# A change to a kernel

A Trainium2 kernel in raw Bass. Each change is traced through the code before it is run; then its result is given, and at the end why.

## The inputs

From the reference program:

~~~python
D_MODEL = 1024
BATCH = 1
SEQ = 256
DEPTH = 1
POOL_WIDTH = D_MODEL // 2
POOL_WINDOWS = (2, 4, 8, 16)
POOL_GROUPS = len(POOL_WINDOWS)
POOL_GC = POOL_WIDTH // POOL_GROUPS
HEAD_DIM = 64
ATTN_HEADS = (D_MODEL // 2) // HEAD_DIM
ATTN_WIDTH = ATTN_HEADS * HEAD_DIM
MOBA_BLOCK = 256
MOBA_TOPK = 3
QUERY_CHUNK = 64
ROPE_THETA = 500000.0
ROT_DIM = HEAD_DIM // 4
N_BRANCH = 2
IN_WIDTH = 2 * POOL_WIDTH + 4 * ATTN_WIDTH + N_BRANCH * D_MODEL
EPS = 1e-6
DEPTH_2 = 2
CHUNK = 64
Q_BLOCK = 128
N_HEADS_SB = 8
N_HEADS_DIFF = 4
N_HEADS_CHUNK = D_MODEL // HEAD_DIM
D_SB = N_HEADS_SB * HEAD_DIM
D_DIFF = N_HEADS_DIFF * 2 * HEAD_DIM
D_MIX = D_SB + D_DIFF
D_IN_EVEN = 3 * D_SB + 3 * D_DIFF
ROT_DIM_2 = HEAD_DIM // 4
LEFT_CHUNKS = 8
BAND = (LEFT_CHUNKS + 1) * CHUNK
REL_CLIP = 128
N_REL = 2 * REL_CLIP + 1
D_FF_DENSE = 2816
N_EXPERTS = 8
TOP_K = 2
D_FF_EXPERT = 3584
RMS_EPS = 1e-6
N_EVEN = (DEPTH_2 + 1) // 2
N_ODD = DEPTH_2 // 2
F32 = jnp.float32
DEPTH_3 = 2
def setup_inputs(seed=0):
    out = dict(first_inputs(seed))
    for name, value in second_inputs(seed + 1).items():
        if name != "x":
            out[name + "_2"] = value
    for name, value in third_inputs(seed + 2).items():
        if name != "x":
            out[name + "_3"] = value
    return out
def setup_inputs(seed=0):
    import zlib
    import numpy as np
    out = dict(_drawn_inputs(seed))
    spreads = {}
    factors = {'b_ada': 2.69,
     'ev_q_norm_2': 3.016,
     'od_attn_norm_2': 2.671,
     'od_q_norm_2': 3.609,
     'od_k_norm_2': 3.009,
     'nsa_pe_k_3': 64.0,
     'nsa_pe_v_3': 4.875,
     'norm_g_3': 3.029,
     'nsa_w_ck1_3': 4.294,
     'nsa_w_ck2_3': 4.076}
    for name, (base, spread) in spreads.items():
        noise = np.random.default_rng([zlib.crc32(name.encode()), seed]).standard_normal(out[name].shape)
        drawn = base * np.exp(spread * noise) if base else spread * noise
        out[name] = jnp.asarray(drawn.astype(out[name].dtype))
    for name, factor in factors.items():
        out[name] = (out[name] * factor).astype(out[name].dtype)
    return out
~~~

## The kernel

This version passes the check below. Parts that the changes do not touch are left out, as marked.

~~~python
from contextlib import ExitStack
import numpy as np
import concourse.bass as bass
from concourse import mybir
F32 = mybir.dt.float32
F32R = mybir.dt.float32r
BF16 = mybir.dt.bfloat16
I32 = mybir.dt.int32
ALU = mybir.AluOpType
ACT = mybir.ActivationFunctionType
AX = mybir.AxisListType
S = 256
TT = S // 128
D = 1024
KD = D // 128
# ... lines 16 to 19 left out
EPS = 1e-6
# ... lines 21 to 44 left out
SM = {}
# ... lines 46 to 83 left out
def build(nc, t):
    ctx = ExitStack()
    with ctx:
# ... lines 87 to 90 left out
        X = sb("X", [128, TT, D])
# ... lines 92 to 95 left out
        P = sb("P", [128, TT, 5120])
        QT = sb("QT", [128, 8, S])
        KT = sb("KT", [128, 8, S])
        O = sb("O", [128, TT, D])
# ... lines 100 to 105 left out
        half = sb("half", [128, 2])
# ... lines 107 to 116 left out
        stat = sb("stat", [128, 64])
# ... lines 118 to 122 left out
        bank = [ctx.enter_context(nc.psum_tensor(f"bank{b}", [128, 512], F32)) for b in range(8)]
        E = [scr[:, 384 * i:384 * i + 384] for i in range(3)]
        E_KEYS, E_COLS = KT[:, 4:6, :].rearrange("p a s -> p (a s)")[:, 0:384], P[:, 0, 512:896]
# ... lines 126 to 141 left out
        def kcols(w, c0, n, k0=0, nk=KD):
# ... lines 143 to 190 left out
        for f, (c0, n) in enumerate(ff):
# ... lines 192 to 239 left out
        consumed = sem("consumed")
# ... lines 241 to 250 left out
        def parts(n, nk, width):
# ... lines 252 to 269 left out
        class Transposes:
            def __init__(self, items, split=False, banks=(4, 5, 6, 7)):
                self.banks = banks
                self.items, self.n, self.split = items, -(-len(items) // 2), split
                self.b, self.ba, self.bd = base["turn"], base["turn_act"], base["turn_dve"]
                self.na = self.n if split else (self.n + 1) // 2
                self.nd = self.n if split else self.n // 2
                base["turn"] += self.n
                base["turn_act"] += self.na
                base["turn_dve"] += self.nd
# ... lines 280 to 322 left out
        class HeadTransposes:
            def __init__(self, queries, keys):
                self.groups = [(False, *q) for q in queries] + [(True, *k) for k in keys]
                self.n = len(self.groups)
                self.b, self.ba, self.bd = base["turn"], base["turn_act"], base["turn_dve"]
                self.na, self.nd = (self.n + 1) // 2, self.n // 2
                base["turn"] += self.n
                base["turn_act"] += self.na
                base["turn_dve"] += self.nd
            def pe(self, pe, first=0, end=None):
                for i in range(first, self.n if end is None else end):
# ... lines 334 to 336 left out
                    for j, src in enumerate(srcs):
                        for tt in range(TT):
                            at_ = j * S + (1 - tt if key else tt) * 128
                            last = nc.tensor.transpose(bank[4 + i % 4][:, at_:at_ + 128], src(tt), ident[:, :])
                    last.then_inc(turn_ready, 1)
            def act(self, act, first=0, end=None):
                for i in range(first, self.n if end is None else end, 2):
# ... lines 344 to 346 left out
                    nc.scalar.activation(dest, src, ACT.Copy, scale=how).then_inc(turn_act, 1)
            def dve(self, dve, first=0, end=None):
                for i in range(first + 1, self.n if end is None else end, 2):
# ... lines 350 to 359 left out
        def three(out, x, wt, k, start, stop, check=False):
            nc.tensor.matmul(out, x[0], wt[0][:, k, :], start=start, stop=False, skip_group_check=check)
            nc.tensor.matmul(out, x[0], wt[1][:, k, :], start=False, stop=False, skip_group_check=check)
            return nc.tensor.matmul(out, x[1], wt[0][:, k, :], start=False, stop=stop, skip_group_check=check)
        class Project:
            def __init__(self, jobs, lhs, scale=None, narrow=None, tall=None, by_parts=0):
                self.jobs, self.lhs, self.scale, self.by_parts = jobs, lhs, scale, by_parts
                self.narrow, self.tall = narrow, tall
                self.ba = base["proj_act"]
                base["proj_act"] += len(jobs)
            def out(self, c, tt):
                return bank[4 + tt if c == 2 and self.by_parts == 3 else (2 * c + tt) % 4]
            def pe(self, pe, operand, beside={}, late=None):
# ... lines 373 to 375 left out
                for c, part in steps:
                    chunks, width, _, _ = self.jobs[c]
# ... lines 378 to 381 left out
                    n, k0, nk = chunks[part]
                    if (c, part) in beside:
                        beside[c, part]()
                    wt = take(pe, n)
                    if c == self.narrow:
                        self.columns(pe, wt)
                        continue
                    order = [(tt, k) for tt in range(TT) for k in range(nk)]
                    if c == 0:
                        order = [(tt, k) for k in range(nk) for tt in range(TT)]
                    for tt, k in order:
                        if (c, part, tt) in beside and k == 0:
                            beside[c, part, tt]()
                        if late and c == 0 and tt == 0 and k0 + k == 2:
                            late()
                        if c == 0 and tt == 0:
                            operand.wait_tiles(pe, k0 + k + 1)
                        last = three(self.out(c, tt)[:, 0:width], self.lhs(k0 + k, tt), wt, k,
                                     k0 + k == 0, k0 + k == KD - 1, check=True)
                    last.then_inc(consumed, 1)
            def columns(self, pe, wt):
                out = bank[2 * self.narrow % 4][0:self.jobs[self.narrow][1], 0:S]
                for k in range(KD):
                    for j, (wk, x) in enumerate(((wt[0], XTH), (wt[1], XTH), (wt[0], XTL))):
                        last = nc.tensor.matmul(out, wk[:, k, :], x[:, k, :], start=k == 0 and j == 0,
                                                stop=k == KD - 1 and j == 2, skip_group_check=True)
                last.then_inc(consumed, 1)
# ... lines 409 to 425 left out
            def act(self, act, beside={}, during={}):
                for c, (chunks, width, dest, func) in enumerate(self.jobs):
                    split_until(act, beyond(chunks[-1][0], SPLIT - 1))
                    if c in during:
                        during[c]()
                    used(act, chunks[-1][0])
                    if c == self.narrow:
                        nc.scalar.activation(self.tall, bank[2 * c % 4][0:width, 0:S], ACT.Copy).then_inc(tall_set, 1)
# ... lines 434 to 440 left out
                        beside[c]()
            def dve(self, dve, beside={}, during={}):
                for c, (chunks, _, _, _) in enumerate(self.jobs):
                    split_until(dve, beyond(chunks[-1][0], SPLIT - 1))
                    if c in during:
                        during[c]()
                    if c in beside:
                        dve.wait_ge(proj_act, self.ba + c + 1)
                        beside[c]()
# ... lines 450 to 457 stand in the diff
                total = self.chunks[-1][1] + self.chunks[-1][2]
                for n, k0, nk in self.chunks:
                    if late and n == self.chunks[1][0] and not late_k:
                        late()
                    if operand:
# ... lines 463 to 468 stand in the diff
                    if other_tokens and n == self.chunks[0][0]:
                        order = [(k, half, tt) for tt in range(TT) for k in range(nk) for half in range(2)]
                    for k, half, tt in order:
                        if other_tokens and n == self.chunks[0][0] and (k, half, tt) == (0, 0, 1):
                            other_tokens()
                        if late and late_k and n == self.chunks[1][0] and (k, half, tt) == (late_k, 0, 0):
                            late()
                        if closing and k == 0 and PARTS.index((half, tt)) in between:
                            between[PARTS.index((half, tt))]()
                        cut = [x[:, :, half * 512:half * 512 + 512] for x in wt]
                        last = three(self.outs(half, tt)[:, :], self.lhs(k0 + k, tt), cut, k,
                                     first and k0 + k == 0, last_ and k0 + k == total - 1, check=True)
                        if closing and k == nk - 1 and (half, tt) != PARTS[-1]:
                            last.then_inc(self.part_ps, 1)
                    last.then_inc(consumed, 1)
            def early_splits(self, eng):
                split_until(eng, beyond(self.chunks[-1][0], SPLIT - 2))
            def splits(self, eng):
                split_until(eng, beyond(self.chunks[-1][0], SPLIT - 1))
            def wait(self, eng):
                used(eng, self.chunks[-1][0])
        class Attention:
            def __init__(self, units, dv, bias, finish, pe_mask=None, bias_ready=None, fourth=E_COLS, spare_ready=None):
                self.spare_ready = spare_ready
                self.units, self.dv, self.bias, self.finish = units, dv, bias, finish
                self.pe_mask, self.bias_ready = pe_mask, bias_ready
                self.E = E + [fourth]
                self.G = 512 // dv
                self.u, self.g = base["unit"], base["group"]
                base["unit"] += len(units)
                base["group"] += len(units) // self.G
            def score_bank(self, i):
                return bank[(2 if i // 2 == 1 else 4) + i % 2]
            def scores(self, pe, p):
# ... lines 503 to 511 left out
                for t0, (a, n) in enumerate(((0, 128), (128, 256))):
# ... lines 513 to 526 left out
            def weigh(self, pe, j):
# ... lines 528 to 531 left out
                v, p, o = self.units[j][2], PT[j % 2], slice(uu * self.dv, (uu + 1) * self.dv)
# ... lines 533 to 538 left out
            def pe(self, pe, early=None, first=0):
                N = len(self.units) // 2
                for p in range(N + 2):
                    if first <= p < N:
# ... lines 543 to 552 left out
            def act(self, act):
                for i in range(len(self.units)):
# ... lines 555 to 558 left out
                    for t0, (a, n) in enumerate(((0, 128), (128, 256))):
                        e = self.E[i % 4][:, a:a + n]
                        last = nc.scalar.activation(e, e, ACT.Exp, bias=nmax[:, i % 4, t0:t0 + 1], scale=-1.0,
                                                    accum_out=rs[:, g % 2, t0, uu:uu + 1])
                    last.then_inc(exped, 1)
            def highest(self, dve, i):
# ... lines 565 to 569 left out
                for t0, (a, n) in enumerate(((0, 128), (128, 256))):
                    last = nc.vector.tensor_tensor_reduce(out=self.E[i % 4][:, a:a + n], in0=self.score_bank(i)[:, a:a + n],
                                                          in1=self.bias(i, t0), scale=1.0, scalar=3.0e38,
                                                          op0=ALU.add, op1=ALU.min,
                                                          accum_out=nmax[:, i % 4, t0:t0 + 1])
# ... lines 575 to 613 left out
        def pcols(c0, i):
            return [lambda tt, c=c0 + 256 * i + 128 * j: P[:, tt, c:c + 128] for j in range(2)]
        def query_pairs(c0, n, first, scale):
            return [(pcols(c0, i), pair(QT, first // 2 + i), scale) for i in range(n // 2)]
        def key_pairs(c0, n, first):
            return [(pcols(c0, i), pair(KT, first // 2 + i), 1.0) for i in range(n // 2)]
        def head(h, first=0, key=None):
            rows = slice(64 * (h % 2), 64 * (h % 2) + 64)
            return QT[rows, first + h // 2, :], KT[rows, first + (h // 2 if key is None else key), :]
# ... lines 623 to 630 left out
        ss_ready, ms_ready = sem("ss_ready"), sem("ms_ready")
        to_exp, exp_made, roped = sem("to_exp"), sem("exp_made"), sem("roped")
        x_ready, squared, x_half, y_half, x_done, o_copied, out_ps = (
            sem("norm_" + x) for x in ("x", "squared", "half", "y_half", "done", "copied", "out_ps"))
        PARTS = ((0, 0), (0, 1), (1, 0), (1, 1))
# ... lines 636 to 671 left out
        GAIN = KT[:, 4:8, :].rearrange("p k s -> p (k s)")
# ... lines 673 to 675 left out
        def halves_out(chunks, scale=None):
# ... lines 677 to 707 left out
        st_z, st_ln, st_sp, st_r, st_w, st_v, st_done = (sem("st_" + x) for x in ("z", "ln", "sp", "r", "w", "v", "done"))
# ... lines 709 to 748 left out
        P4 = Project([(c_in3[i], 512, pcol(512 * i, 512), ACT.Copy) for i in range(6)], xt, scale=0)
# ... lines 750 to 758 left out
        T5 = Transposes(normed(("od_ffn", 0), X), split=True)
# ... lines 760 to 767 left out
        at_ = [0]
        def pview(n):
            at_[0] += n
            return flatP[:, at_[0] - n:at_[0]]
        MHT = [[x[:, :, :].rearrange("p k s -> p (k s)")[:, 512 * b:512 * b + 512] for x in (HTH, HTL)] for b in range(2)]
        MHID = pview(4 * 512).rearrange("p (a b n) -> p a b n", a=2, b=2)
        MY = pview(D)
# ... lines 775 to 796 left out
        assert at_[0] <= 5120
# ... lines 798 to 805 left out
        rows = nc.dram_tensor("rows", ((TILE_MAX + 1) * 128, D), F32, kind="Internal").ap()
# ... lines 807 to 812 left out
        T6 = Transposes(normed(("norm3", 0), X), split=True)
# ... lines 814 to 816 left out
        P6 = Project([(c_in4[0], 512, pcol(0, 512), ACT.Copy), (c_f, 16, lambda tt: FX[:, tt, :], ACT.Copy)]
                     + [(c_in4[i], 512, pcol(512 * i, 512), ACT.Copy) for i in range(1, 6)]
# ... lines 819 to 825 left out
        def c_bias(i, t0):
            at_ = (4096 if i < 8 else 1024) + 256 * (i % 4)
            return P[:, (i % 8) // 4, at_ + 128 * (1 - t0):at_ + 256]
# ... lines 829 to 841 left out
        T7 = Transposes(normed(("norm3", 8), X), split=True)
        P7 = Project([(c_in5[i], 512, pcol(in5_order[i], 512), ACT.Copy) for i in range(5)]
# ... lines 844 to 879 left out
            return P[:, tt, 4096 + 512 * (g % 2):4608 + 512 * (g % 2)]
        w_made, w_added = sem("w_made"), sem("w_added")
        def last_ready(dve, i):
            if i == 0:
                dve.wait_ge(mask_set, 3)
        def gate7(dve):
            dve.wait_ge(w_added, 6)
            gate_half(dve, g7, 0)
        A7 = Attention([(*head(h, key=b * 4 + h // 4), values((1792, 2304)[b] + 64 * (h // 4), 64))
                              for b in range(2) for h in range(16)], 64, masked, nsa_finish, bias_ready=last_ready,
# ... lines 890 to 895 stand in the diff
        def link(dve, ins):
            counts["dve"] += 1
            ins.then_inc(dve_chain, 1)
            dve.wait_ge(dve_chain, counts["dve"])
        def link_act(act, ins):
            counts["act"] += 1
            ins.then_inc(act_chain, 1)
            act.wait_ge(act_chain, counts["act"])
        def link_pool(pool, ins):
            counts["pool"] += 1
            ins.then_inc(pool_chain, 1)
            pool.wait_ge(pool_chain, counts["pool"])
        def reach(eng, signal, count, n, per_tile=MOE_CHUNKS):
            eng.wait_ge(signal, moe_tiles[eng.engine] * per_tile + count if after_moe(n) else count)
        def take(pe, n):
            _, nk, width = stream[n]
            reach(pe, lo_made, n + 1, n)
            return parts(n, nk, width)
        def accumulate(dve, n):
            kind, h, k0, nk = ada[n]
            acc = ADA_GATE if kind == "gate" else ADA_SUM[kind, h]
            last_ = kind != "gate" and k0 + nk == (4 if (kind, h) == ("shift", 1) else KD)
            for k in range(nk):
                wk, ck = slot_ap(n, *stream[n][1:])[:, k, :], C[:, k0 + k:k0 + k + 1]
                if k0 + k == 0 and kind != "gate":
                    ins = nc.vector.tensor_scalar(acc, wk, ck, None, ALU.mult)
                else:
                    ins = nc.vector.scalar_tensor_tensor(out=acc, in0=wk, scalar=ck, in1=acc, op0=ALU.mult, op1=ALU.add)
                if k < nk - 1 or not last_:
                    link(dve, ins)
            if last_:
# ... lines 927 to 930 left out
        def split_hi(act, n, nk, width):
            wh = parts(n, nk, width)[0]
            nc.scalar.activation(wh, slot_ap(n, nk, width), ACT.Copy).then_inc(hi_made, 1)
        def split_lo(dve, n, nk, width):
            wh, wl = parts(n, nk, width)
            nc.vector.tensor_tensor(wl, slot_ap(n, nk, width), wh.bitcast(F32), ALU.subtract).then_inc(lo_made, 1)
        def split_until(eng, end):
            start = next_split.get(eng.engine, 0)
            limit = len(stream) if eng.engine in moe_tiles else N0
            for n in range(start, min(end, limit)):
                _, nk, width = stream[n]
                if eng.engine == mybir.EngineType.Activation:
                    if n not in ada:
                        reach(eng, landed[n % RING], 16 * (n // RING + 1), n, 16 * MOE_CHUNKS // RING)
                        if order_of(n) >= SPLIT:
                            reach(eng, consumed, order_of(n) - SPLIT + 1, n)
# ... lines 947 to 956 left out
        def used(eng, n):
            reach(eng, consumed, order_of(n) + 1, n)
        def inverse_roots(dve, view, width):
            counts["root"] = counts.get("root", 0) + 1
            nc.vector.tensor_scalar(view, view, 1.0 / width, EPS, ALU.mult, ALU.add).then_inc(ss_ready, 1)
            dve.wait_ge(ms_ready, counts["root"])
            link(dve, nc.vector.reciprocal(view, view))
        def roots(act, view):
            counts["act_root"] = counts.get("act_root", 0) + 1
            act.wait_ge(ss_ready, counts["act_root"])
            nc.scalar.activation(view, view, ACT.Sqrt).then_inc(ms_ready, 1)
        def rms(dve):
            counts["squares"] = counts.get("squares", 0) + TT
            counts["root"] = counts.get("root", 0) + 1
            dve.wait_ge(squared, counts["squares"])
            link(dve, nc.vector.tensor_scalar(stat[:, 0:2], stat[:, 0:2], 1.0 / D, EPS, ALU.mult, ALU.add))
            nc.vector.reciprocal(stat[:, 0:2], stat[:, 0:2]).then_inc(ss_ready, 1)
        def scaled(eng, kind="root"):
            eng.wait_ge(ms_ready, counts[kind])
        def rms_act(act, scratch):
            for tt in range(TT):
                counts["act_rms"] = counts.get("act_rms", 0) + 1
                act.wait_ge(x_ready, counts["act_rms"])
                nc.scalar.activation(scratch[:, tt, :], X[:, tt, :], ACT.Square,
                                     accum_out=stat[:, tt:tt + 1]).then_inc(squared, 1)
            roots(act, stat[:, 0:2])
        def square(act, tt, src, col0=0, to=1):
            nc.scalar.activation(P[:, to, tt * D:tt * D + D], src[:, tt, :], ACT.Square,
                                 accum_out=stat[:, col0 + tt:col0 + tt + 1]).then_inc(squared, 1)
        def halves_ready(pe, seam):
            def ready(i):
                pe.wait_ge(x_half, 4 * seam + (2 if i < 2 else 4))
# ... lines 989 to 991 left out
        def late_tiles(pe, seam, T):
            pe.wait_ge(x_half, 4 * seam + 3)
            return lambda: T.pe(pe, halves_ready(pe, seam), 2)
        def norm_act(act, seam, T):
            T.act(act, 0, 2)
            act.wait_ge(x_half, 4 * seam + 3)
            square(act, 0, X)
            T.act(act, 2)
            act.wait_ge(x_half, 4 * seam + 4)
            square(act, 1, X)
        def add_to_x(dve, seam, last_part, T, before=lambda: None, beside=lambda: None, outs=lambda half, tt: bank[2 * tt + half]):
            before()
            for i, (half, tt) in enumerate(PARTS):
# ... lines 1005 to 1010 left out
                xs = X[:, tt, half * 512:half * 512 + 512]
                nc.vector.tensor_tensor(xs, outs(half, tt)[:, :], xs, ALU.add).then_inc(x_half, 1)
# ... lines 1013 to 1015 left out
        def add_product(dve, seam, stage, T=None):
            add_to_x(dve, seam, lambda: stage.wait(dve), T, lambda: stage.early_splits(dve), lambda: stage.splits(dve),
                     stage.outs)
# ... lines 1019 to 1035 left out
        def head_sums(dve, c0):
# ... lines 1037 to 1039 left out
            for tt in range(TT):
                last = nc.vector.tensor_reduce(stat[:, 16 + 16 * tt:32 + 16 * tt],
                                               O[:, tt, :].rearrange("p (h d) -> p h d", d=DH), AX.X, ALU.add)
            link(dve, last)
            counts["root"] = counts.get("root", 0) + 1
            nc.vector.tensor_scalar(stat[:, 16:48], stat[:, 16:48], 1.0 / DH, EPS, ALU.mult, ALU.add).then_inc(ss_ready, 1)
        def head_norm(dve, c0, gains):
            dve.wait_ge(ms_ready, counts["root"])
            link(dve, nc.vector.reciprocal(stat[:, 16:48], stat[:, 16:48]))
            for tt in range(TT):
                v = P[:, tt, c0:c0 + D].rearrange("p (h d) -> p h d", d=DH)
# ... lines 1051 to 1053 left out
            for tt in range(TT):
                for h, n, name in gains:
                    v = P[:, tt, c0 + h * DH:c0 + (h + n) * DH].rearrange("p (h d) -> p h d", d=DH)
# ... lines 1057 to 1062 left out
        def expert_chunk(n):
            what, j, _ = moe_order[(n - N0) % MOE_CHUNKS]
            return (2, D) if what == "down" or pieces(j) == 4 else (4, 512)
# ... lines 1066 to 1070 left out
        def gathered_hi(act, w):
            for j in range(2):
                act.wait_ge(m_x, w * 2 + (j + 1))
                for k in range(4):
                    last = nc.scalar.activation(XTH[:, 4 * j + k, 0:128], bank[1 + 2 * j][:, k * 128:k * 128 + 128], ACT.Copy,
# ... lines 1076 to 1104 left out
        def scatter_last(pe, w, seam):
            pe.wait_ge(m_ya, w + 1)
            pe.wait_ge(m_yd, w + 1)
            for half, tt in PARTS:
                if (half, tt) == PARTS[-1]:
                    T6.pe(pe, halves_ready(pe, seam), 0, 2)
                last = nc.tensor.matmul(bank[2 * tt + half][:, :], MCOMB[:, tt * 128:tt * 128 + 128],
                                        MY[:, half * 512:half * 512 + 512], start=True, stop=True)
                last.then_inc(m_s if (half, tt) == PARTS[-1] else out_ps, 1)
        def moe_hi(act, w, cs):
            for c in cs:
                n = N0 + c
                act.wait_ge(landed[n % RING], w * (16 * MOE_CHUNKS // RING) + 16 * (n // RING + 1))
                act.wait_ge(consumed, w * MOE_CHUNKS + (order_of(n) - SPLIT + 1))
# ... lines 1119 to 1126 left out
        def _(sp):
            def load(n):
                ap, nk, width = stream[n]
                if n >= RING:
                    reach(sp, lo_made, n - RING + 1, n)
                if n - RING in beside_sum:
                    sp.wait_ge(ada_made, 4)
                sp.dma_start(slot_ap(n, nk, width), ap).then_inc(landed[n % RING], 16)
            for n in range(N0):
                if n == c_in2[0][0][0]:
                    at_, wide = SM["subln"]
                    with nc.allow_non_contiguous_dma(reason="one column"):
                        sp.dma_start(SUBLN, t["small"][at_:at_ + wide].rearrange("(p o) -> p o", o=1)).then_inc(lam_in, 16)
                if n == c_in2[2][1][0]:
                    TM1.wait(sp)
                    for j in range(2):
                        for b in range(2):
                            sp.dma_start(P[:, j, 3072:5120].rearrange("p (h b n) -> p h b n", h=8, b=2)[:, :, b, :],
                                         t["rel"][:, 8 * j:8 * j + 8, 128 * (1 - b):128 * (1 - b) + 128]).then_inc(rel_in, 16)
                if n == 1:
                    for tt in range(TT):
                        sp.dma_start(X[:, tt, :], t["x"].rearrange("b (t p) n -> p (b t) n", p=128)[:, tt, :]).then_inc(ada_in, 16)
# ... lines 1149 to 1151 left out
            def load_expert(i, e):
                for c, (what, f, half_) in enumerate(moe_order):
                    n = N0 + c
                    sp.wait_ge(lo_made, i * MOE_CHUNKS + (n - RING + 1))
                    if what == "down":
                        k0 = 4 * f + 2 * half_
                        src = down[e, k0 * 128:(k0 + 2) * 128, :].rearrange("e (k p) n -> p (e k) n", p=128)
# ... lines 1159 to 1163 left out
                    sp.dma_start(slot_ap(n, *expert_chunk(n)), src).then_inc(landed[n % RING], 16)
                    if c == 8 and moe_tiles.get(sp.engine) is not None:
                        sp.wait_ge(m_ya, i + 1)
                        sp.wait_ge(m_yd, i + 1)
                        sp.dma_start(blocks[bass.ds(i, 1), :, :].rearrange("w p n -> p (w n)"), MY).then_inc(y_sent, 16)
                    if c == 24:
                        sp.wait_ge(rows_sent, 64)
                        sp.wait_ge(m_x, 2 * i + 2)
                        sp.dma_start(MX, blocks[bass.ds(i + 1, 1), :, :].rearrange("w p n -> p (w n)")).then_inc(row_in, 16)
            load_expert(0, slice(0, 1))
            sp.wait_ge(list_set, 1)
            tiles = sp.value_load(WORK[0:1, TILE_MAX:TILE_MAX + 1], min_val=NEXP, max_val=TILE_MAX)
            moe_tiles[sp.engine] = tiles
            with sp.Fori(1, tiles) as i:
                e = sp.value_load(WORK[0:1, bass.ds(i, 1)], min_val=0, max_val=NEXP - 1)
# ... lines 1179 to 1190 stand in the diff
                                (past01, 1.0), (neg_tri, -1.0), (neg_ones, -1.0), (ones, 1.0), (half, 0.0)):
                nc.gpsimd.memset(tile[:, :], value).then_inc(ones_set, 1)
            pool.wait_ge(ones_set, 9)
            def select(tile, step, base, multiplier, op, fill):
                nc.gpsimd.affine_select(out=tile, in_=tile, compare_op=op, fill=fill, base=base,
                                        pattern=[[step, 128]], channel_multiplier=multiplier).then_inc(const_set, 1)
            select(ident[:, :], -1, 0, 1, ALU.not_equal, 1.0)
            select(identb[:, :], -1, 0, 1, ALU.not_equal, 1.0)
            for a in (0, 256):
# ... lines 1200 to 1203 left out
            nc.gpsimd.memset(half[0:64, 0:1], 1.0).then_inc(const_set, 1)
            pool.wait_ge(const_set, 7)
            nc.gpsimd.memset(half[64:128, 1:2], 1.0).then_inc(const_set, 1)
# ... lines 1207 to 1224 left out
            pool.wait_ge(ms_ready, 2)
            for tt in range(TT):
                nc.gpsimd.tensor_scalar(X[:, tt, :], O[:, tt, :], stat[:, tt:tt + 1], None, ALU.mult).then_inc(x_done, 1)
            pool.wait_ge(x_done, 2)
# ... lines 1229 to 1252 left out
            for half_ in range(2):
                pool.wait_ge(x_half, 4 * 3 + 2 * half_ + 2)
                nc.gpsimd.tensor_copy(O[:, :, 512 * half_:512 * half_ + 512],
                                      X[:, :, 512 * half_:512 * half_ + 512]).then_inc(o_copied, 1)
# ... lines 1257 to 1266 left out
            counts["pool"] += 1
# ... lines 1268 to 1293 left out
            for c in range(2):
                for tt in range(TT):
# ... lines 1296 to 1300 left out
                    pool.indirect_dma_start(out=X[:, tt, :], out_offset=None, in_=rows,
# ... lines 1302 to 1327 left out
        def _(act):
# ... lines 1329 to 1334 left out
            for tt in range(TT):
                nc.scalar.activation(XN[:, tt, :], X[:, tt, :], ACT.Copy, scale=stat[:, tt:tt + 1]).then_inc(xn_set, 1)
# ... lines 1337 to 1362 left out
            act.dma_start(ADA_GATE[0:1, :], t["b_ada"][:, 2 * D:3 * D]).then_inc(gate_bias, 16)
# ... lines 1364 to 1369 left out
            act.dma_start(GAIN, t["g_final"].partition_broadcast(128)).then_inc(gfin_in, 16)
# ... lines 1371 to 1373 left out
            for half_ in range(2):
                nc.scalar.activation(GATE[:, 512 * half_:512 * half_ + 512], bank[half_][:, :], ACT.Copy).then_inc(gate_set, 1)
# ... lines 1376 to 1378 left out
            act.wait_ge(x_half, 3)
# ... lines 1380 to 1382 left out
            act.wait_ge(x_half, 4)
            square(act, 1, X)
            for tt in range(TT):
                act.wait_ge(y_half, 1 + tt)
# ... lines 1387 to 1427 left out
            act.dma_start(rows.rearrange("(w p) n -> p w n", p=128),
                          ZEROS.unsqueeze(1).to_broadcast([128, TILE_MAX + 1, D])).then_inc(zeros_sent, 16)
# ... lines 1430 to 1433 left out
            for g in range(2):
                act.wait_ge(grouped, A2.g + g + 1)
                for tt in range(TT):
                    for h in range(2 * g, 2 * g + 2):
                        last = nc.scalar.activation(P[:, tt, 1024 + 128 * h:1152 + 128 * h], O[:, tt, 512 + 128 * h:640 + 128 * h], ACT.Square,
                                                    accum_out=stat[:, 8 + 4 * tt + h:9 + 4 * tt + h])
                last.then_inc(o_squared, 1)
            roots(act, stat[:, 8:16])
            act.wait_ge(o2, 1)
            for h in range(4):
                v = O[:, 1, 512 + 128 * h:640 + 128 * h]
                last = nc.scalar.activation(v, v, ACT.Copy, scale=stat[:, 12 + h:13 + h])
# ... lines 1446 to 1452 left out
            roots(act, stat[:, 0:2])
            scaled(act, "act_root")
            act.wait_ge(zeros_sent, 16)
            for f, (c0, n) in enumerate(ff):
# ... lines 1457 to 1465 left out
                for tt in range(TT):
                    last = nc.scalar.activation(HTH[:, 0:n // 128, tt * 128:tt * 128 + 128],
                                                bank[5 + 2 * tt][:, 0:n].rearrange("p (k s) -> p k s", s=128), ACT.Copy)
# ... lines 1469 to 1471 left out
            roots(act, stat[:, 0:2])
            scaled(act, "act_root")
            P4.act(act, {2: lambda: roots(act, stat[:, 16:48]), 4: lambda: roots(act, stat[:, 16:48])})
            TQ4.act(act)
            act.wait_ge(rw_in, 16)
            nc.scalar.activation(RH, RW[:, :, :], ACT.Copy).then_inc(r_hi, 1)
# ... lines 1478 to 1486 left out
            nc.scalar.activation(LGT, bank[0][0:NEXP, 0:S], ACT.Copy).then_inc(lg_out, 1)
            roots(act, stat[:, 0:2])
# ... lines 1489 to 1495 left out
            with act.Fori(0, tiles) as w:
                def hidden_hi(f):
                    act.wait_ge(m_T, w * CF + (f + 1))
                    nc.scalar.activation(MHT[f % 2][0], bank[4 + f % 2][:, :], ACT.Copy).then_inc(m_Th, 1)
                done = SPLIT
                for j, (f0, f1) in enumerate(pairs_):
# ... lines 1502 to 1504 left out
                    act.wait_ge(consumed, w * MOE_CHUNKS + (order_of(N0) + last_gate + 1))
# ... lines 1506 to 1518 left out
                act.wait_ge(consumed, w * MOE_CHUNKS + (order_of(N0) + MOE_CHUNKS))
                act.wait_ge(y_sent, 16 * w + 16)
                nc.scalar.activation(MY[:, 0:512], bank[6][:, :], ACT.Copy, scale=MG).then_inc(m_ya, 1)
# ... lines 1522 to 1524 left out
            roots(act, stat[:, 0:2])
            scaled(act, "act_root")
            def forget():
                act.wait_ge(f_in, 1)
                link_act(act, nc.scalar.activation(FA, FX, ACT.Abs))
                link_act(act, nc.scalar.activation(FA, FA, ACT.Exp, scale=-1.0))
# ... lines 1531 to 1540 left out
            roots(act, stat[:, 0:2])
            scaled(act, "act_root")
            def block_hi(i, j):
# ... lines 1544 to 1546 left out
                nc.scalar.activation(XBH, block_tiles(i, j), ACT.Copy).then_inc(c_hi, 1)
# ... lines 1548 to 1550 left out
            def hidden_copy(i):
                act.wait_ge(c_hT, i + 1)
                nc.scalar.activation(CHT[i], bank[6 + i][:, 0:256], ACT.Copy).then_inc(c_hTh, 1)
# ... lines 1554 to 1562 left out
                         3: lambda: (TQ7.act(act, 0, 4), block_hi(1, 0)), 4: lambda: hidden_act(1),
                         5: gates_act},
                   {3: lambda: hidden_act(0), 4: lambda: (hidden_copy(0), block_hi(1, 1)), 6: weights_exp})
            TQ7.act(act, 4)
            A7.act(act)
            TO7[0].act(act)
            A7.wait(act)
            act.dma_start(GAIN, t["final_g_3"].partition_broadcast(128)).then_inc(gfin2_in, 16)
            split_until(act, c_out5[2][0] + 1)
            TO7[1].act(act)
# ... lines 1573 to 1588 stand in the diff
            link(dve, nc.vector.tensor_copy(vec[:, 0:NVEC_IN], bank[7][:, 0:NVEC_IN]))
            dve.sem_inc(vec_set, 1)
            split_until(dve, 1)
            dve.wait_ge(ada_in, 16 * TT)
            dve.sem_inc(x_ready, TT)
            rms(dve)
            split_until(dve, 2)
            dve.wait_ge(vec_ready, 2)
            nc.vector.tensor_copy(vec[:, NVEC_IN:NVEC], bank[7][:, NVEC_IN:NVEC]).then_inc(vec_set, 1)
            dve.wait_ge(vec_set, 2)
# ... lines 1599 to 1676 left out
            for s, (stage, c0) in enumerate(((UP1, 3072), (AUP1, 4096))):
                stage.splits(dve)
                for i, (half, tt) in enumerate(PARTS):
# ... lines 1680 to 1683 left out
                    m = P[:, tt, c0 + half * 512:c0 + half * 512 + 512]
                    nc.vector.tensor_tensor(m, stage.outs(half, tt)[:, :], m, ALU.mult).then_inc(up_used, 1)
                    if s:
                        dve.wait_ge(up_used, 4 + i + 1)
                        both_ = P[:, tt, 3072 + half * 512:3584 + half * 512]
# ... lines 1689 to 1694 left out
            for i, (half_, tt) in enumerate(PARTS):
# ... lines 1696 to 1700 left out
                at_h = slice(half_ * 512, half_ * 512 + 512)
                link(dve, nc.vector.tensor_tensor(O[:, tt, at_h], bank[2 * tt + half_][:, :], GATE[:, at_h], ALU.mult))
                nc.vector.tensor_tensor(X[:, tt, at_h], X[:, tt, at_h], O[:, tt, at_h], ALU.add).then_inc(x_half, 1)
# ... lines 1704 to 1706 left out
            dve.wait_ge(x_half, 4)
            for tt in range(TT):
                nc.vector.tensor_tensor(O[:, tt, :], X[:, tt, :], GAIN, ALU.mult).then_inc(y_half, 1)
                if tt == 0:
                    split_until(dve, c_in2[1][0][0] + 1)
            counts["squares"] += 2 * TT
            counts["root"] += 1
            dve.wait_ge(squared, counts["squares"])
            r1, r2 = stat[:, 0:2], stat[:, 2:4]
            nc.vector.tensor_scalar(r2, r2, 1.0 / D, None, ALU.mult)
            link(dve, nc.vector.tensor_scalar(r1, r1, 1.0 / D, EPS, ALU.mult, ALU.add))
            link(dve, nc.vector.reciprocal(r1, r1))
            link(dve, nc.vector.tensor_tensor(r2, r2, r1, ALU.mult))
            link(dve, nc.vector.tensor_scalar(r2, r2, EPS, None, ALU.add))
            link(dve, nc.vector.reciprocal(r2, r2))
            nc.vector.tensor_tensor(r2, r2, r1, ALU.mult).then_inc(ss_ready, 1)
            def lambdas():
                dve.wait_ge(lam_in, 32)
                for k in range(2):
                    last = nc.vector.tensor_tensor_reduce(out=scr[:, 64 * k:64 * k + 64], in0=LAMS[:, 128 * k:128 * k + 64],
                                                          in1=LAMS[:, 128 * k + 64:128 * k + 128], scale=1.0,
                                                          scalar=0.0, op0=ALU.mult, op1=ALU.add, accum_out=lam[:, 2 + k:3 + k])
                last.then_inc(to_exp, 1)
            def first_sums():
                dve.wait_ge(x_done, 2)
# ... lines 1732 to 1798 left out
            add_to_x(dve, 3, lambda: OUT4[1].wait(dve), T5, lambda: moe_lo(dve, 0, [0]), lambda: moe_lo(dve, 0, [1]), OUT4[1].outs)
# ... lines 1800 to 1862 left out
            with dve.Fori(0, tiles) as w:
# ... lines 1864 to 1873 left out
                for j, (f0, f1) in enumerate(pairs_):
# ... lines 1875 to 1888 left out
                    dve.wait_ge(consumed, w * MOE_CHUNKS + (order_of(N0) + last_up + 1))
# ... lines 1890 to 1898 left out
                dve.wait_ge(consumed, w * MOE_CHUNKS + (order_of(N0) + MOE_CHUNKS))
# ... lines 1900 to 1939 left out
            def blocks(i, groups):
                dve.wait_ge(c_T, i + 1)
                for g in groups:
# ... lines 1943 to 1945 left out
                    for h in range(2):
                        rows = slice(64 * h, 64 * h + 64)
# ... lines 1948 to 1985 left out
            def compressed_turned():
                dve.wait_ge(c_kT, 1)
                for a in range(2):
                    rows = slice(64 * a, 64 * a + 64)
# ... lines 1990 to 1992 left out
            def compressed_weights():
# ... lines 1994 to 1998 left out
                for tt in range(TT):
# ... lines 2000 to 2003 left out
                    link(dve, nc.vector.tensor_reduce(sums[tt], cs_v[tt], AX.X, ALU.max))
                    nc.vector.tensor_tensor(cs_v[tt], cs_v[tt], sums[tt].unsqueeze(2).to_broadcast([128, 16, CPAD]),
                                            ALU.subtract).then_inc(q_m, 1)
                for tt in range(TT):
                    keep = con("cm01")[:, tt * CPAD:tt * CPAD + CPAD].unsqueeze(1).to_broadcast([128, 16, CPAD])
                    dve.wait_ge(q_e, tt + 1)
                    link(dve, nc.vector.tensor_reduce(sums[tt], cs_v[tt], AX.X, ALU.add))
# ... lines 2011 to 2030 left out
                        last = nc.vector.tensor_copy(ov[:, 2 * r + b], src)
                last.then_inc(q_o, 1)
            A7.dve(dve, lambda: TO7[0].dve(dve), lambda: gate7(dve))
            A7.wait(dve)
            dve.wait_ge(w_added, 8)
            gate_half(dve, g7, 1)
            split_until(dve, c_out5[2][0] + 1)
            TO7[1].dve(dve)
            OUT7[0].splits(dve)
# ... lines 2040 to 2068 stand in the diff
            pe.wait_ge(vec_in, 16)
            pe.wait_ge(const_set, N_CONST)
            nc.tensor.transpose(bank[7][:, 0:NVEC_IN], O[0:NVEC_IN, 1, 0:128],
                                ident[0:NVEC_IN, 0:NVEC_IN]).then_inc(vec_ready, 1)
            def idle_products(b, n):
                for _ in range(n):
                    nc.tensor.matmul(bank[b][:, 0:384], identb[:, :], mask_past[:, :], start=True, stop=True,
                                     skip_group_check=True)
            def column_sums(out, rows_):
                for m in range(4):
# ... lines 2079 to 2128 left out
            A1.pe(pe, lambda a: TY1.pe(pe, first=a, end=a + 1))
# ... lines 2130 to 2178 left out
            def stick_values(heads):
                for j in heads:
                    pe.wait_ge(st_w, max(j + 1, 6))
                    p, o = ST_E[j], slice(j * 64, j * 64 + 64)
# ... lines 2183 to 2198 left out
            A2.pe(pe, lambda a: TO2[0].pe(pe, first=a, end=a + 1), first=1)
# ... lines 2200 to 2203 left out
            OUT2[0].pe(pe, last_=False, late=other_half2, late_k=1)
            TO2[1].wait(pe)
            OUT2[1].pe(pe, first=False, closes=True, between=early_tiles(pe, 1, T3))
            late3 = late_tiles(pe, 1, T3)
            def hidden(chunks, outs, n, operand=None, between=None):
                for c, k0, nk in chunks:
                    if between and k0:
                        between()
                    wt = take(pe, c)
                    order = [(tt, k) for tt in range(TT) for k in range(nk)]
                    if operand:
                        order = [(tt, k) for k in range(nk) for tt in range(TT)]
                    for tt, k in order:
                        if operand and tt == 0:
                            if k0 + k == 2:
                                late3()
                            operand.wait_tiles(pe, k0 + k + 1)
                        last = three(outs[tt][:, 0:n], xt(k0 + k, tt), wt, k, k0 + k == 0, k0 + k == KD - 1, check=True)
                    last.then_inc(consumed, 1)
# ... lines 2223 to 2249 left out
            A4.pe(pe, lambda a: (pe.wait_ge(grouped, A4.g + 1), TO4[0].pe(pe, first=a, end=a + 1)))
            TO4[0].wait(pe)
            OUT4[0].pe(pe, last_=False, late=lambda: (A4.wait(pe), TO4[1].pe(pe)))
# ... lines 2253 to 2282 left out
            with pe.Fori(0, tiles) as w:
                def product(key, k0, outs):
# ... lines 2285 to 2287 left out
                    wt = parts(n, nk, width)
# ... lines 2289 to 2297 left out
                    last.then_inc(consumed, 1)
# ... lines 2299 to 2366 left out
            A6.pe(pe, lambda a: (pe.wait_ge(g6, 1), TO6[0].pe(pe, first=a, end=a + 1)))
            TO6[0].wait(pe)
            OUT6[0].pe(pe, last_=False, late=lambda: (pe.wait_ge(g6, 2), TO6[1].pe(pe)))
# ... lines 2370 to 2380 left out
            def first_layer_part(i, j):
# ... lines 2382 to 2384 left out
                wt = take(pe, c_ck1[2 * i + j])
# ... lines 2386 to 2388 left out
                last.then_inc(consumed, 1)
# ... lines 2390 to 2395 left out
            def second_layer(i):
                pe.wait_ge(c_hTh, i + 1)
                wt = take(pe, c_ck2[i])
# ... lines 2399 to 2403 left out
                last.then_inc(consumed, 1)
# ... lines 2405 to 2446 left out
            A7.pe(pe, lambda a: (pe.wait_ge(g7, 1), TO7[0].pe(pe, first=a, end=a + 1)))
            TO7[0].wait(pe)
            OUT7[0].pe(pe, last_=False, late=lambda: (pe.wait_ge(g7, 2), TO7[1].pe(pe)))
# ... lines 2450 to 2474 left out
~~~

## The check

Each version is built for the chip and then run in the instruction-level simulator with its race detector on. The run must end, and the outputs must be finite and agree with the reference within bounds. A version can fail by a data race, a semaphore race, a deadlock, NaN or inf, wrong values, a read of memory that it has not written, or a refusal by the build. The simulator fills memory that was never written with NaN and refuses most reads of bytes that still belong to an earlier tile. The race detector takes semaphore waits and drains, with what follows from them, as order. Queue order serves between TensorE's matmuls and transposes, except in the row-tile case below; on another engine it does not order a compute instruction's write after an earlier compute instruction's read, whatever the distance. It also counts as data races, when nothing orders them, two engines on one PSUM bank and 32-partition quadrant, reads included; two matmuls from different row tiles of one tiling mode into one bank and quadrant; and two Pool instructions in which different Q7 cores both read or both write the same 16 partitions, the cores being counted from each operand's start partition. A wait on an engine's compute instruction covers its earlier compute instructions. Most reads of SBUF or PSUM bytes last written under another tensor's name are refused, padding included.

## Change 1, to the kernel above

~~~diff
--- before.py
+++ after.py
@@ -450,8 +450,8 @@
             def wait(self, eng):
                 eng.wait_ge(proj_act, self.ba + len(self.jobs))
         class OutProduct:
-            def __init__(self, chunks, lhs, outs=None, part_ps=None):
-                self.chunks, self.lhs = chunks, lhs
+            def __init__(self, chunks, lhs, outs=None, part_ps=None, cuts=None):
+                self.chunks, self.lhs, self.cuts = chunks, lhs, cuts
                 self.outs, self.part_ps = outs or (lambda half, tt: bank[2 * tt + half]), part_ps or out_ps
             def pe(self, pe, first=True, last_=True, operand=None, closes=False, between={}, late=None, other_tokens=None,
                    late_k=0):
@@ -463,6 +463,14 @@
                         operand.wait_tiles(pe, k0 + nk - (0 if operand.n > 2 else self.chunks[0][1]))
                     wt = take(pe, n)
                     closing = closes and n == self.chunks[-1][0]
+                    if closing and self.cuts:
+                        for i, (half, tt, c0, c1) in enumerate(self.cuts):
+                            cut = [x[:, :, half * 512 + c0:half * 512 + c1] for x in wt]
+                            for k in range(nk):
+                                last = three(self.outs(half, tt)[:, c0:c1], self.lhs(k0 + k, tt), cut, k, False,
+                                             last_ and k0 + k == total - 1, check=True)
+                            last.then_inc(consumed if i == len(self.cuts) - 1 else self.part_ps, 1)
+                        continue
                     order = [(k, half, tt) for k in range(nk) for tt in range(TT) for half in range(2)]
                     if closing:
                         order = [(k, half, tt) for half, tt in PARTS for k in range(nk)]
@@ -890,6 +898,8 @@
                        spare_ready=lambda pe: pe.wait_ge(q_o, 2))
         g7 = sem("g7")
         TO7, OUT7 = halves_out(c_out5)
+        CUTS = ((0, 0, 0, 512), (1, 0, 0, 512), (0, 1, 0, 512), (1, 1, 0, 256), (1, 1, 256, 512))
+        OUT7[1].cuts = CUTS
         out_set, out_sent = sem("out_set"), sem("out_sent")
         counts = {"dve": 0, "act": 0, "pool": 0}
         moe_tiles = {}
@@ -1179,12 +1189,12 @@
                 load_expert(i, bass.ds(e, 1))
             for n in range(N0, len(stream)):
                 load(n)
-            for tt in range(TT):
-                sp.wait_ge(out_set, tt + 1)
-                if tt:
-                    sp.wait_ge(x_done, 3)
-                sp.dma_start(t["out"].rearrange("b (t p) n -> p (b t) n", p=128)[:, tt, :], X[:, tt, :]).then_inc(out_sent, 16)
-            sp.wait_ge(out_sent, 32)
+            out_rows = t["out"].rearrange("b (t p) n -> p (b t) n", p=128)
+            sp.wait_ge(out_set, 1)
+            sp.dma_start(out_rows[:, 0, :], X[:, 0, :]).then_inc(out_sent, 16)
+            sp.wait_ge(out_set, 2)
+            sp.dma_start(out_rows[:, 1, 512:1024], X[:, 1, 512:1024]).then_inc(out_sent, 16)
+            sp.wait_ge(out_sent, 48)
         @block.gpsimd
         def _(pool):
             for tile, value in ((ident, 0.0), (identb, 0.0), (UNSEEN, 0.0), (mask_past, 0.0),
@@ -1573,16 +1583,18 @@
             for i in range(2):
                 OUT7[i].splits(act)
             nc.scalar.activation(stat[:, 60:61], ones[:, 0:1], ACT.Sqrt)
-            for i, (half, tt) in enumerate(PARTS):
+            for i, (half, tt, c0, c1) in enumerate(CUTS):
                 act.wait_ge(x_half, 4 * 6 + i + 1)
-                nc.scalar.activation(P[:, 1, tt * D + half * 512:tt * D + half * 512 + 512], X[:, tt, half * 512:half * 512 + 512],
-                                     ACT.Square, scale=1.0 / D ** 0.5,
-                                     accum_out=stat[:, 50 + 2 * tt + half:51 + 2 * tt + half]).then_inc(squared, 1)
-            for tt in range(TT):
-                roots(act, stat[:, tt:tt + 1])
+                at_ = slice(half * 512 + c0, half * 512 + c1)
+                nc.scalar.activation(P[:, 1, tt * D + at_.start:tt * D + at_.stop], X[:, tt, at_], ACT.Square, scale=1.0 / D ** 0.5,
+                                     accum_out=stat[:, 50 + i:51 + i]).then_inc(squared, 1)
+                if i == 2:
+                    roots(act, stat[:, 0:1])
+            roots(act, stat[:, 1:2])
             scaled(act, "act_root")
-            act.wait_ge(y_half, 6)
-            nc.scalar.activation(X[:, 1, 0:512], O[:, 1, 0:512], ACT.Copy, scale=stat[:, 1:2]).then_inc(x_done, 1)
+            act.wait_ge(y_half, 7)
+            link_act(act, nc.scalar.activation(X[:, 1, 0:512], O[:, 1, 0:512], ACT.Copy, scale=stat[:, 1:2]))
+            act.dma_start(t["out"].rearrange("b (t p) n -> p (b t) n", p=128)[:, 1, 0:512], X[:, 1, 0:512]).then_inc(out_sent, 16)
         @block.vector
         def _(dve):
             dve.wait_ge(vec_ready, 1)
@@ -2040,29 +2052,44 @@
             OUT7[1].early_splits(dve)
             dve.wait_ge(gfin2_in, 16)
             n_squares = counts["squares"]
-            means = stat[:, 50:54]
-            def inverse_mean(tt, n):
-                dve.wait_ge(squared, n_squares + n)
-                link(dve, nc.vector.scalar_tensor_tensor(out=stat[:, tt:tt + 1], in0=means[:, 2 * tt:2 * tt + 1], scalar=EPS,
-                                                         in1=means[:, 2 * tt + 1:2 * tt + 2], op0=ALU.add, op1=ALU.add))
+            means = stat[:, 50:55]
+            def inverse_mean(tt, first, n):
+                dve.wait_ge(squared, n_squares + first + n)
+                link(dve, nc.vector.scalar_tensor_tensor(out=stat[:, tt:tt + 1], in0=means[:, first:first + 1], scalar=EPS,
+                                                         in1=means[:, first + 1:first + 2], op0=ALU.add, op1=ALU.add))
+                if n == 3:
+                    link(dve, nc.vector.tensor_tensor(stat[:, tt:tt + 1], stat[:, tt:tt + 1], means[:, first + 2:first + 3], ALU.add))
                 nc.vector.reciprocal(stat[:, tt:tt + 1], stat[:, tt:tt + 1]).then_inc(ss_ready, 1)
-            for i, (half, tt) in enumerate(PARTS):
-                if i < 3:
+            def added(i):
+                half, tt, c0, c1 = CUTS[i]
+                if i < len(CUTS) - 1:
                     dve.wait_ge(out_ps, 3 * 6 + i + 1)
                 else:
                     OUT7[1].wait(dve)
-                at_h = slice(half * 512, half * 512 + 512)
-                nc.vector.tensor_tensor(X[:, tt, at_h], OUT7[1].outs(half, tt)[:, :], X[:, tt, at_h], ALU.add).then_inc(x_half, 1)
-                if i == 3:
-                    inverse_mean(0, 3)
+                at_ = slice(half * 512 + c0, half * 512 + c1)
+                nc.vector.tensor_tensor(X[:, tt, at_], OUT7[1].outs(half, tt)[:, c0:c1], X[:, tt, at_], ALU.add).then_inc(x_half, 1)
+            def gained(i):
+                half, tt, c0, c1 = CUTS[i]
+                at_ = slice(half * 512 + c0, half * 512 + c1)
                 dve.wait_ge(x_half, 4 * 6 + i + 1)
-                nc.vector.tensor_tensor(O[:, tt, at_h], X[:, tt, at_h], GAIN[:, at_h], ALU.mult).then_inc(y_half, 1)
-            inverse_mean(1, 4)
-            counts["root"] += 2
-            dve.wait_ge(ms_ready, counts["root"] - 1)
-            dve.wait_ge(y_half, 6)
+                nc.vector.tensor_tensor(O[:, tt, at_], X[:, tt, at_], GAIN[:, at_], ALU.mult).then_inc(y_half, 1)
+            for i in range(3):
+                added(i)
+                if i == 2:
+                    inverse_mean(0, 0, 2)
+                gained(i)
+            added(3)
+            counts["root"] += 1
+            scaled(dve)
+            dve.wait_ge(y_half, 4)
             nc.vector.tensor_scalar(X[:, 0, :], O[:, 0, :], stat[:, 0:1], None, ALU.mult).then_inc(out_set, 1)
+            added(4)
+            gained(3)
+            gained(4)
+            inverse_mean(1, 2, 3)
+            counts["root"] += 1
             scaled(dve)
+            dve.wait_ge(y_half, 7)
             nc.vector.tensor_scalar(X[:, 1, 512:1024], O[:, 1, 512:1024], stat[:, 1:2], None, ALU.mult).then_inc(out_set, 1)
         @block.tensor
         def _(pe):
~~~

### Trace

1. The diff, in order.
 - `OutProduct.__init__` gains `cuts`.
 - `OutProduct.pe` gains a branch for the closing chunk. It loops over cuts, writes column ranges of `self.outs(half, tt)` and increments `part_ps` or `consumed`.
 - `CUTS` holds five pieces, and `OUT7[1].cuts = CUTS`.
 - The sync engine's output changes to two DMAs and a wait of 48 on `out_sent`.
 - The scalar tail has five squares into `stat[:, 50:55]`, roots at i == 2 and at the end, a wait of `y_half` 7, and its own output DMA.
 - The vector tail has `inverse_mean(tt, first, n)`, `added`, `gained`, and a new order that finishes tile 0 before cut 4.

2. Coverage of `CUTS`. The pieces are (0,0,0..512), (1,0,0..512), (0,1,0..512), (1,1,0..256) and (1,1,256..512). Each half of each tile is covered exactly once. `cut` takes columns `half*512+c0 : half*512+c1` of the weights and the output takes `c0:c1`, so the widths agree: 512 for the first three, 256 for the last two. `start` is False for all, which matches the old call, where `first and k0 + k == 0` is false on a closing chunk that is not the first. `stop` is set at the last k. The accumulated values are unaffected by the split.

3. Counts on `out_ps`. The earlier code gave three increments per seam, so six earlier seams give 18. The new pass gives an increment after i = 0, 1, 2, 3, hence 19, 20, 21, 22, and `consumed` once at i = 4. `added(i)` waits `3 * 6 + i + 1` for i < 4, which is 19 to 22, then uses `OUT7[1].wait(dve)`. The numbers meet.

4. Could a tensor write still be under way in a bank that the vector engine reads? For i = 0 the tensor engine writes `outs(0, 0)`, increments, and moves to `outs(1, 0)`. The vector engine reads `outs(0, 0)[:, 0:512]` while `outs(1, 0)` is written. With the default mapping `bank[2 * tt + half]` these are banks 0 and 1, so there is no overlap. i = 1 moves from bank 1 to bank 2, and i = 2 from bank 2 to bank 3. These three are separate.

5. The same question for i = 3. The tensor engine issues `three(self.outs(1, 1)[:, 0:256], ...)` for all k, and the last one carries `then_inc(self.part_ps, 1)`, raising `out_ps` to 22. The next trip, i = 4, issues `three(self.outs(1, 1)[:, 256:512], ...)`. No wait stands in the branch: `take(pe, n)` ran before the loop, and the loop has only matmuls and increments. `self.outs` is called with (half, tt) alone, so both cuts get the same PSUM tensor, bank 3 under the default mapping; an override in `halves_out` would also be called with identical arguments.
 On the vector engine, `added(3)` waits `out_ps` at 22 and then runs `tensor_tensor(X[:, 1, 512:768], OUT7[1].outs(1, 1)[:, 0:256], ...)`. That wait covers cut 3's matmuls and earlier ones, not cut 4's. The wait for the last matmul, `OUT7[1].wait(dve)`, is reached only in `added(4)`, after `added(3)`, the scaled wait and the tile 0 output.

6. Do disjoint columns close it? The Trainium skill's PSUM page states that a tensor write and a vector read in one bank and quadrant collide even at different columns, and that guarding must be by bank and quadrant. Both accesses span all 128 partitions: the tokens of a tile fill the output partitions and `X[:, tt, ...]` is 128 rows. So all four quadrants are shared. The check counts two engines on one bank and quadrant as a data race. The finding is a read in `added(3)` unordered against cut 4's matmuls.

7. Could an indirect path order them? For the read to follow cut 4, the vector engine would have to have waited on something raised by cut 4 or later; before `added(3)` it waits on `out_ps` up to 22, `squared`, `x_half` and its own chain. For cut 4 to follow the read, the tensor engine would have to wait on `x_half` 28 or on something raised after it, and it has no such wait between cut 3 and cut 4. Neither order exists, so the pair is unordered on every schedule.

8. Remaining places: semaphores of the tail. `x_half` goes 25 to 29, and scalar squares wait `4 * 6 + i + 1`, the same. `y_half` starts from 2 and goes 3, 4 (cuts 0, 1), 5, 6, 7. The vector engine waits 4 before writing `X[:, 0, :]`, which covers `gained(0)` and `gained(1)`. The scalar waits 7 before writing `X[:, 1, 0:512]`, which covers `gained(2)`'s read of it.

9. Deadlock? `inverse_mean(0, 0, 2)` needs `squared` + 2, from squares 0 and 1, which need `x_half` 25 and 26. The scalar then does square 2 on `x_half` 27, raised by `added(2)` before `inverse_mean`. Its `roots` waits `ss_ready`, which the reciprocal raises. The vector engine's `scaled` then sees `ms_ready`. For tile 1, `added(4)` raises 29, squares 3 and 4 raise `squared` + 5, `inverse_mean(1, 2, 3)` adds `stat` columns 52, 53 and 54, and the second `roots` follows. The chain is acyclic, and EPS is added once per tile.

10. Output. The sync engine sends tile 0 after `out_set` 1 and the second half of tile 1 after 2. The scalar sends `X[:, 1, 0:512]` after `link_act` has waited for its write. Three DMAs give 48, which is the final wait. `X[:, 0, :]` is overwritten after `ms_ready`, hence after the scalar's squares of tile 0. These suspicions close.

11. Weighing. Arithmetic, counts and the finish chain hold. The split of one bank into two cuts lets `added(3)` read bank (1, 1) while cut 4 writes it, with no wait between them in either direction. The forecast is a data race in the form of a PSUM bank conflict, met on every schedule by a detector that goes by order.

Verdict before the run: it fails with a data race (chance of passing: 4 in 100).

### Result

The version failed with a data race.

~~~text
PsumBankConflict: PSUM bank conflict (core 0): DVE READ(bank7) and the earlier PE WRITE(bank7) both use PSUM bank 7, partitions 0-31, and nothing orders them: the earlier instruction is PE instruction #9014 and engine DVE is only synchronized with PE instructions through #9008.
Prior Instruction I-11334 :  PE Matmult out=[dt.float32@bank7_set+256:[[512, 128], [1, 256]]] in=[dt.float32r@WH_set+1792:[[6144, 128], [1, 256]], dt.float32r@XTL_set+1920:[[2048, 128], [1, 128]]] start_tensor_calc=False stop_tensor_calc=True tile_size=(128, 128) tile_position=(0, 0)  update:S[consumed]++1
Current Instruction I-5092 : DVE TensorTensor wait:S[norm_out_ps]>=22 out=[dt.float32@X_set+1536:[[2048, 128], [1, 256]]] in=[dt.float32@bank7_set:[[512, 128], [1, 256]], dt.float32@X_set+1536:[[2048, 128], [1, 256]]] op=AluOpType.add  update:S[norm_half]++1
~~~

## Trying a fix

Step 5 of the trace found it: `added(3)`, waiting `norm_out_ps` >= 22, reads bank7 while the last cut's Matmult writes bank7+256. PE #9014 raises `consumed`; DVE is ordered only through #9008. The read needs `OUT7[1].wait(dve)`, and moving it behind tile 0 keeps that finish early.

~~~diff
--- before.py
+++ after.py
@@ -2063,5 +2063,5 @@
             def added(i):
                 half, tt, c0, c1 = CUTS[i]
-                if i < len(CUTS) - 1:
+                if i < 3:
                     dve.wait_ge(out_ps, 3 * 6 + i + 1)
                 else:
@@ -2079,11 +2079,11 @@
                     inverse_mean(0, 0, 2)
                 gained(i)
-            added(3)
             counts["root"] += 1
             scaled(dve)
             dve.wait_ge(y_half, 4)
             nc.vector.tensor_scalar(X[:, 0, :], O[:, 0, :], stat[:, 0:1], None, ALU.mult).then_inc(out_set, 1)
+            added(3)
+            gained(3)
             added(4)
-            gained(3)
             gained(4)
             inverse_mean(1, 2, 3)
~~~

Both reads of bank7 now follow the `consumed` increment of the last cut, so no matmul can be under way there. Tile 0 needs only squares 0 and 1 and `y_half` 4, so the move adds no cycle. `x_half` still ends at 29 and `y_half` at 7, and `gained(3)` now waits for 28 before `added(4)` raises 29. The remaining risk is a fault in the output tail that the early stop hid. Chance of passing: 88 in 100.

The patched version passed the check.

The run confirms that waiting for `consumed` before both reads closes the race (simulator only; not run on a chip). The patch cures the fault. It gives up the overlap of `added(3)` with cut 4. A tensor-engine wait on `x_half` 28 before cut 4, in the failing order, is another place. "Tile 0 needs only squares 0 and 1" is false: its `roots` follows square 2, which needs `x_half` 27.

## Why change 1 failed

The deciding rule is in the check and on the Trainium skill's PSUM page: two engines on one bank and quadrant collide, even at disjoint columns. Before the change, `OUT7[1].wait(dve)` stood before the only add from this bank. By that page a chip would be harmed when the two overlap: PSUM_COLLISION is raised and colliding reads return wrong data (not run).

The trace in hindsight. The forecast was right, and by the real cause. Steps 5 and 6 decided it. Steps 4 and 5 used the default banks, because the body of `halves_out` is left out; step 5 gave bank 3 as conditional and said that an override changes nothing. The message shows that the default does not hold, so step 4's bank numbers do not apply, though its argument was only about separate halves. The message confirms step 3's 22 and says nothing of the tail of steps 8 to 10. The patched version passes with the same totals there, though it moves `added(3)` behind the tile 0 output and puts `gained(3)` before `added(4)`.

To carry over. When a PSUM result is cut by columns so that evacuation can start earlier, check whether the later columns are in the same bank and quadrants: a semaphore raised after the first columns does not order the read against the remaining matmuls.
